# Cross-chunk SSD product moved from fp32 to split float32r matmuls, with its scratch buffers and cross-engine handshakes rearranged

A Trainium2 kernel in raw Bass, reviewed for correctness before it was run.

## The reference

~~~python
import math
import jax, jax.numpy as jnp
from jax import lax
import numpy as np
D_MODEL = 2048
BATCH = 1
SEQ = 256
DEPTH = 2
N_A_LAYERS = DEPTH // 2
N_B_LAYERS = DEPTH - N_A_LAYERS
SSM_EXPAND = 2
D_INNER = SSM_EXPAND * D_MODEL
SSM_HEADDIM = 64
N_SSM_HEADS = D_INNER // SSM_HEADDIM
N_SSM_GROUPS = 8
HEADS_PER_GROUP = N_SSM_HEADS // N_SSM_GROUPS
D_STATE = 128
CONV_W = 4
SSD_CHUNK = 128
GN = N_SSM_GROUPS * D_STATE
CONV_DIM = D_INNER + 2 * GN
D_IN_PROJ = D_INNER + CONV_DIM + N_SSM_HEADS
HEAD_DIM = 64
N_Q_HEADS = D_MODEL // HEAD_DIM
N_KV_HEADS = 8
Q_PER_KV = N_Q_HEADS // N_KV_HEADS
WINDOW = 128
KV_WIDTH = N_KV_HEADS * HEAD_DIM
ROPE_THETA = 10000.0
ATTN_SCALE = 1.0 / math.sqrt(HEAD_DIM)
D_FF = 4 * D_MODEL
DEEPNORM_ALPHA = (2.0 * DEPTH) ** 0.25
DEEPNORM_BETA = (8.0 * DEPTH) ** -0.25
LN_EPS = 1e-5
RMS_EPS = 1e-5
kernel_name = 'yoco_ssd_swa_sink_hybrid'
def _layernorm(x, g, b):
    xf = x.astype(jnp.float32)
    mu = jnp.mean(xf, axis=-1, keepdims=True)
    var = jnp.mean(jnp.square(xf - mu), axis=-1, keepdims=True)
    y = (xf - mu) * lax.rsqrt(var + LN_EPS) * g.astype(jnp.float32) + b.astype(jnp.float32)
    return y.astype(x.dtype)
def _ssd_chunked_scan(xs, dt, A, Bm, Cm):
    bsz, length = xs.shape[0], xs.shape[1]
    n_chunks = length // SSD_CHUNK
    def to_chunks(t):
        return jnp.moveaxis(t.reshape(bsz, n_chunks, SSD_CHUNK, *t.shape[2:]), 1, 0)
    xdt = xs.astype(jnp.float32) * dt[..., None]
    dA = dt * A
    causal = jnp.tril(jnp.ones((SSD_CHUNK, SSD_CHUNK), dtype=bool))
    def step(state, inp):
        xdt_c, dA_c, b_c, c_c = inp
        cs = jnp.cumsum(dA_c, axis=1)
        seg = cs[:, :, None] - cs[:, None, :]
        decay = jnp.exp(jnp.where(causal[None, :, :, None, None], seg, -jnp.inf))
        cb = jnp.einsum('bign,bjgn->bgij', c_c, b_c)
        y_intra = jnp.einsum('bgij,bijgh,bjghp->bighp', cb, decay, xdt_c)
        y_inter = jnp.einsum('bign,bghpn->bighp', c_c, state) * jnp.exp(cs)[..., None]
        to_end = jnp.exp(cs[:, -1:] - cs)
        new_state = (state * jnp.exp(cs[:, -1])[..., None, None]
                     + jnp.einsum('bjgn,bjgh,bjghp->bghpn', b_c, to_end, xdt_c))
        return new_state, y_intra + y_inter
    state0 = jnp.zeros((bsz, N_SSM_GROUPS, HEADS_PER_GROUP, SSM_HEADDIM, D_STATE), jnp.float32)
    _, y = lax.scan(step, state0, (to_chunks(xdt), to_chunks(dA),
                                   to_chunks(Bm.astype(jnp.float32)),
                                   to_chunks(Cm.astype(jnp.float32))))
    return jnp.moveaxis(y, 0, 1).reshape(bsz, length, N_SSM_GROUPS, HEADS_PER_GROUP, SSM_HEADDIM)
def _mamba2_mixer(h, w_in, conv_w, conv_b, dt_bias, A_log, D_skip, norm_w, w_out):
    bsz, length, _ = h.shape
    zxbcdt = h @ w_in
    z = zxbcdt[..., :D_INNER]
    xbc = zxbcdt[..., D_INNER:D_INNER + CONV_DIM]
    dt_raw = zxbcdt[..., D_INNER + CONV_DIM:]
    xbc = lax.conv_general_dilated(
        xbc, conv_w[:, None, :].astype(xbc.dtype), window_strides=(1,),
        padding=[(CONV_W - 1, 0)], dimension_numbers=('NWC', 'WIO', 'NWC'),
        feature_group_count=CONV_DIM)
    xbc = jax.nn.silu(xbc + conv_b)
    xs = xbc[..., :D_INNER].reshape(bsz, length, N_SSM_GROUPS, HEADS_PER_GROUP, SSM_HEADDIM)
    Bm = xbc[..., D_INNER:D_INNER + GN].reshape(bsz, length, N_SSM_GROUPS, D_STATE)
    Cm = xbc[..., D_INNER + GN:].reshape(bsz, length, N_SSM_GROUPS, D_STATE)
    dt = jax.nn.softplus(dt_raw.astype(jnp.float32) + dt_bias.astype(jnp.float32))
    dt = dt.reshape(bsz, length, N_SSM_GROUPS, HEADS_PER_GROUP)
    A = -jnp.exp(A_log.astype(jnp.float32)).reshape(N_SSM_GROUPS, HEADS_PER_GROUP)
    y = _ssd_chunked_scan(xs, dt, A, Bm, Cm)
    y = y + D_skip.astype(jnp.float32).reshape(N_SSM_GROUPS, HEADS_PER_GROUP)[..., None] * xs.astype(jnp.float32)
    y = y.reshape(bsz, length, D_INNER) * jax.nn.silu(z.astype(jnp.float32))
    yg = y.reshape(bsz, length, N_SSM_GROUPS, D_INNER // N_SSM_GROUPS)
    yg = yg * lax.rsqrt(jnp.mean(jnp.square(yg), axis=-1, keepdims=True) + RMS_EPS)
    y = yg.reshape(bsz, length, D_INNER) * norm_w.astype(jnp.float32)
    return y.astype(h.dtype) @ w_out
def _rope_tables(length):
    inv_freq = ROPE_THETA ** (-jnp.arange(0, HEAD_DIM, 2, dtype=jnp.float32) / HEAD_DIM)
    ang = jnp.arange(length, dtype=jnp.float32)[:, None] * inv_freq[None, :]
    return jnp.cos(ang), jnp.sin(ang)
def _rope(t, cos, sin):
    tf = t.astype(jnp.float32)
    t1, t2 = tf[..., :HEAD_DIM // 2], tf[..., HEAD_DIM // 2:]
    c, s = cos[None, :, None, :], sin[None, :, None, :]
    return jnp.concatenate([t1 * c - t2 * s, t2 * c + t1 * s], axis=-1).astype(t.dtype)
def _shared_kv(h, kv_w, cos, sin):
    bsz, length, _ = h.shape
    kv = h @ kv_w
    k = kv[..., :KV_WIDTH].reshape(bsz, length, N_KV_HEADS, HEAD_DIM)
    v = kv[..., KV_WIDTH:].reshape(bsz, length, N_KV_HEADS, HEAD_DIM)
    return _rope(k, cos, sin), v
def _swa_sink_attention(h, w_q, sinks, w_o, k, v, cos, sin):
    bsz, length, _ = h.shape
    n_blocks = length // WINDOW
    q = _rope((h @ w_q).reshape(bsz, length, N_Q_HEADS, HEAD_DIM), cos, sin)
    qb = jnp.moveaxis(q.reshape(bsz, n_blocks, WINDOW, N_KV_HEADS, Q_PER_KV, HEAD_DIM), 1, 0)
    def band(t):
        tp = jnp.pad(t, ((0, 0), (WINDOW, 0), (0, 0), (0, 0)))
        prev = tp[:, :length].reshape(bsz, n_blocks, WINDOW, N_KV_HEADS, HEAD_DIM)
        cur = t.reshape(bsz, n_blocks, WINDOW, N_KV_HEADS, HEAD_DIM)
        return jnp.moveaxis(jnp.concatenate([prev, cur], axis=2), 1, 0)
    kb, vb = band(k), band(v)
    qi = jnp.arange(WINDOW)[:, None]
    kc = jnp.arange(2 * WINDOW)[None, :]
    dist = qi + WINDOW - kc
    in_band = (dist >= 0) & (dist < WINDOW)
    sink = sinks.astype(jnp.float32).reshape(N_KV_HEADS, Q_PER_KV)[None, :, :, None, None]
    def one_block(args):
        q_blk, k_blk, v_blk, blk_idx = args
        s = jnp.einsum('bqkgd,bckd->bkgqc', q_blk, k_blk).astype(jnp.float32) * ATTN_SCALE
        valid = in_band & ((blk_idx > 0) | (kc >= WINDOW))
        s = jnp.where(valid, s, -jnp.inf)
        m = jnp.maximum(jnp.max(s, axis=-1, keepdims=True), sink)
        p = jnp.exp(s - m)
        w = p / (jnp.sum(p, axis=-1, keepdims=True) + jnp.exp(sink - m))
        return jnp.einsum('bkgqc,bckd->bqkgd', w.astype(v_blk.dtype), v_blk)
    o = lax.map(one_block, (qb, kb, vb, jnp.arange(n_blocks)))
    o = jnp.moveaxis(o, 0, 1).reshape(bsz, length, N_Q_HEADS * HEAD_DIM)
    return o @ w_o
def _sqrelu_mlp(h, w1, w2):
    return jnp.square(jax.nn.relu(h @ w1)) @ w2
def setup_inputs(seed: int = 0) -> dict:
    key = jax.random.key(seed)
    ks = jax.random.split(key, 20)
    f32 = jnp.float32
    nrm = lambda k, shape, scale: jax.random.normal(k, shape, f32) * scale
    x = jax.random.normal(ks[0], (BATCH, SEQ, D_MODEL), f32)
    a_w_in = nrm(ks[1], (N_A_LAYERS, D_MODEL, D_IN_PROJ), D_MODEL ** -0.5)
    a_conv_w = nrm(ks[2], (N_A_LAYERS, CONV_W, CONV_DIM), CONV_W ** -0.5)
    a_conv_b = nrm(ks[3], (N_A_LAYERS, CONV_DIM), 0.02)
    dt0 = jnp.exp(jax.random.uniform(ks[4], (N_A_LAYERS, N_SSM_HEADS), f32,
                                     math.log(1e-3), math.log(1e-1)))
    a_dt_bias = dt0 + jnp.log(-jnp.expm1(-dt0))
    a_A_log = jnp.log(jax.random.uniform(ks[5], (N_A_LAYERS, N_SSM_HEADS), f32, 1.0, 16.0))
    a_D = 1.0 + nrm(ks[6], (N_A_LAYERS, N_SSM_HEADS), 0.1)
    a_norm_w = 1.0 + nrm(ks[7], (N_A_LAYERS, D_INNER), 0.02)
    a_w_out = nrm(ks[8], (N_A_LAYERS, D_INNER, D_MODEL), DEEPNORM_BETA * D_INNER ** -0.5)
    kv_w = jnp.concatenate([
        nrm(ks[9], (D_MODEL, KV_WIDTH), D_MODEL ** -0.5),
        nrm(ks[10], (D_MODEL, KV_WIDTH), DEEPNORM_BETA * D_MODEL ** -0.5)], axis=1)
    b_w_q = nrm(ks[11], (N_B_LAYERS, D_MODEL, N_Q_HEADS * HEAD_DIM), D_MODEL ** -0.5)
    b_sinks = nrm(ks[12], (N_B_LAYERS, N_Q_HEADS), 0.5)
    b_w_o = nrm(ks[13], (N_B_LAYERS, N_Q_HEADS * HEAD_DIM, D_MODEL),
                DEEPNORM_BETA * (N_Q_HEADS * HEAD_DIM) ** -0.5)
    mlp_w1 = nrm(ks[14], (DEPTH, D_MODEL, D_FF), DEEPNORM_BETA * D_MODEL ** -0.5)
    mlp_w2 = nrm(ks[15], (DEPTH, D_FF, D_MODEL), DEEPNORM_BETA * D_FF ** -0.5)
    ln_g = 1.0 + nrm(ks[16], (DEPTH, 2, D_MODEL), 0.02)
    ln_b = nrm(ks[17], (DEPTH, 2, D_MODEL), 0.02)
    return {'x': x, 'a_w_in': a_w_in, 'a_conv_w': a_conv_w, 'a_conv_b': a_conv_b,
            'a_dt_bias': a_dt_bias, 'a_A_log': a_A_log, 'a_D': a_D, 'a_norm_w': a_norm_w,
            'a_w_out': a_w_out, 'kv_w': kv_w, 'b_w_q': b_w_q, 'b_sinks': b_sinks,
            'b_w_o': b_w_o, 'mlp_w1': mlp_w1, 'mlp_w2': mlp_w2, 'ln_g': ln_g, 'ln_b': ln_b}
def reference(x, a_w_in, a_conv_w, a_conv_b, a_dt_bias, a_A_log, a_D, a_norm_w, a_w_out,
              kv_w, b_w_q, b_sinks, b_w_o, mlp_w1, mlp_w2, ln_g, ln_b):
    length = x.shape[1]
    cos, sin = _rope_tables(length)
    h = x
    k_shared, v_shared = None, None
    for layer in range(DEPTH):
        if layer < N_A_LAYERS:
            mix = _mamba2_mixer(h, a_w_in[layer], a_conv_w[layer], a_conv_b[layer],
                                a_dt_bias[layer], a_A_log[layer], a_D[layer],
                                a_norm_w[layer], a_w_out[layer])
        else:
            if layer == N_A_LAYERS:
                k_shared, v_shared = _shared_kv(h, kv_w, cos, sin)
            j = layer - N_A_LAYERS
            mix = _swa_sink_attention(h, b_w_q[j], b_sinks[j], b_w_o[j],
                                      k_shared, v_shared, cos, sin)
        h = _layernorm(DEEPNORM_ALPHA * h + mix, ln_g[layer, 0], ln_b[layer, 0])
        h = _layernorm(DEEPNORM_ALPHA * h + _sqrelu_mlp(h, mlp_w1[layer], mlp_w2[layer]),
                       ln_g[layer, 1], ln_b[layer, 1])
    return h
_drawn_inputs = setup_inputs
def setup_inputs(seed=0):
    import zlib
    import numpy as np
    out = dict(_drawn_inputs(seed))
    spreads = {}
    factors = {'a_conv_b': 6.149, 'a_norm_w': 23.728, 'b_sinks': 29.712}
    for name, (base, spread) in spreads.items():
        noise = np.random.default_rng([zlib.crc32(name.encode()), seed]).standard_normal(out[name].shape)
        drawn = base * np.exp(spread * noise) if base else spread * noise
        out[name] = __import__('jax').numpy.asarray(drawn.astype(out[name].dtype))
    for name, factor in factors.items():
        out[name] = (out[name] * factor).astype(out[name].dtype)
    return out
~~~

## The kernel before

This version passed the check below.

Parts that the change does not touch are left out, as marked.

~~~python
from collections import defaultdict
from contextlib import contextmanager
import numpy as np
import concourse.bass as bass
from concourse import mybir
F32 = mybir.dt.float32
F32R = mybir.dt.float32r
ACT = mybir.ActivationFunctionType
ALU = mybir.AluOpType
AX = mybir.AxisListType
P = 128
T = 256
NH = T // P
D = 2048
KT = D // P
DI = 4096
NG = 8
GH = 8
HD = 64
GW = GH * HD
DS = 128
NHD = NG * GH
FF = 8192
KV = 8
QB = 4
WIN = 128
BLK = 512
ALPHA = float((2.0 * 2) ** 0.25)
EPS = 1e-5
SCALE = HD ** -0.5
NEG = -1.0e30
COL_Z, COL_XS, COL_B, COL_C, COL_DT = 0, DI, 2 * DI, 2 * DI + NG * DS, 2 * DI + 2 * NG * DS
CH = 1024
RAW = 4
RING = 8
LEAD = 6
GROUP_CHUNKS = 20
SLAB_CHUNKS = 32
K_ID, K_TRI, K_STRI, K_AMASK, K_COS, K_SIN, K_END = 0, 128, 256, 384, 640, 704, 768
UNITS = [(b, c, j) for b in range(QB) for c in range(2) for j in range(2)]
FILLS = [("q", 1, 6), ("q", 1, 7)] + [("q", nb, c) for nb in (2, 3) for c in range(8)] + [
    ("o", nb, c) for cs in (range(4), range(4, 6)) for nb in (0, 1) for c in cs]
FILLS_OF_UNIT = [2, 2, 2, 2, 2, 2, 2, 2, 2, 2, 2, 1, 1, 2, 2, 2]
OUT_CHUNKS_IN_UNITS = 12
# ... lines 45 to 47 left out
OUTPUT_PIECES = [(h, slice(c, c + BLK)) for h in range(NH) for c in range(0, D, BLK)]
# ... lines 49 to 79 left out
def build(nc, t, out):
    w_hi_done = nc.alloc_semaphore("w_hi_done")
    w_split = nc.alloc_semaphore("w_split")
    w_used = nc.alloc_semaphore("w_used")
    first_hi_done = nc.alloc_semaphore("first_hi_done")
    first_split = nc.alloc_semaphore("first_split")
    zeros_ready = nc.alloc_semaphore("zeros_ready")
    act_hi_done = nc.alloc_semaphore("act_hi_done")
    act_split = nc.alloc_semaphore("act_split")
    o_split = nc.alloc_semaphore("o_split")
    cross_out = nc.alloc_semaphore("cross_out")
    dve_step = nc.alloc_semaphore("dve_step")
    pool_step = nc.alloc_semaphore("pool_step")
    group_sums = nc.alloc_semaphore("group_sums")
    clamped = nc.alloc_semaphore("clamped")
    nab_ready = nc.alloc_semaphore("nab_ready")
    uexp_ready = nc.alloc_semaphore("uexp_ready")
    dt_ready = nc.alloc_semaphore("dt_ready")
    cs_ready = nc.alloc_semaphore("cs_ready")
    cs_turned = nc.alloc_semaphore("cs_turned")
    decayed = nc.alloc_semaphore("decayed")
    conv_done = nc.alloc_semaphore("conv_done")
    tanh_done = nc.alloc_semaphore("tanh_done")
    xT_ready = nc.alloc_semaphore("xT_ready")
    z_tanh_done = nc.alloc_semaphore("z_tanh_done")
    xdt_ready = nc.alloc_semaphore("xdt_ready")
    m_ready = nc.alloc_semaphore("m_ready")
    y_ready = nc.alloc_semaphore("y_ready")
    y_squared = nc.alloc_semaphore("y_squared")
    rstd_ready = nc.alloc_semaphore("rstd_ready")
    y_normed = nc.alloc_semaphore("y_normed")
    yT_done = nc.alloc_semaphore("yT_done")
    mean_var_ready = nc.alloc_semaphore("mean_var_ready")
    normed = [nc.alloc_semaphore(f"h{h}_normed") for h in range(NH)]
    dve_affine = nc.alloc_semaphore("dve_affine")
    act_affine = nc.alloc_semaphore("act_affine")
    half_done = nc.alloc_semaphore("half_done")
    centred = nc.alloc_semaphore("centred")
    res_ready = nc.alloc_semaphore("res_ready")
    f_squared = nc.alloc_semaphore("f_squared")
    ftok_ready = nc.alloc_semaphore("ftok_ready")
    k_turned = nc.alloc_semaphore("k_turned")
    keys_out = nc.alloc_semaphore("keys_out")
    keys_doubled = nc.alloc_semaphore("keys_doubled")
    q_turned = nc.alloc_semaphore("q_turned")
    maxima_ready = nc.alloc_semaphore("maxima_ready")
    exps_ready = nc.alloc_semaphore("exps_ready")
    full = [nc.alloc_semaphore(f"full{b}") for b in range(8)]
    free = [nc.alloc_semaphore(f"free{b}") for b in range(8)]
    output_ready = nc.alloc_semaphore("output_ready")
    loaded = [nc.alloc_semaphore(f"loaded{s}") for s in range(RAW)]
    ident_in = nc.alloc_semaphore("ident_in")
    consts_in = nc.alloc_semaphore("consts_in")
    vectors_in = nc.alloc_semaphore("vectors_in")
    per_head_in = nc.alloc_semaphore("per_head_in")
    x_in = [nc.alloc_semaphore(f"x_in{g}") for g in range(4)]
    dt_summed = nc.alloc_semaphore("dt_summed")
    x_again_in = nc.alloc_semaphore("x_again_in")
    gains_in = nc.alloc_semaphore("gains_in")
    rows_out = nc.alloc_semaphore("rows_out")
    rows_in = nc.alloc_semaphore("rows_in")
    out_done = nc.alloc_semaphore("out_done")
    cs_rows = nc.dram_tensor("cs_rows", (NHD, T), F32).ap()
# ... lines 143 to 178 left out
    small = place("small", [P, 112])
    scr = (at[0] + 31) // 32 * 32
    space = nc.sbuf_usable_end - scr
    def region(start, limit):
        pos = [start]
        def put(name, shape, dtype=F32):
            x = place(name, shape, dtype, pos[0])
            pos[0] += (int(np.prod(shape[1:])) * 4 + 31) // 32 * 32
            assert pos[0] <= limit, (name, pos[0] - limit)
            return x
        return put
    end = nc.sbuf_usable_end
    put = region(res_at, res_at + NH * D * 4)
    em = put("em", [P, NH, GH * P])
    xdt = put("xdt", [P, NH, GW])
    xD = put("xD", [P, NH, GW])
    xin = place("xin", [P, NH, D], F32, res_at)
    put = region(scr, end)
    xT = put("xT", [P, 2, 6, T])
    xpad = put("xpad", [P, 2, 3 + T + 1])
    xh = put("xh", [P, 2, T])
    thb = put("thb", [P, 2, T])
    yb = put("yb", [P, NH, GW])
    zs = put("zs", [P, NH, GW])
    xde = put("xde", [P, GW])
    bcb = put("bcb", [P, 3, P])
    st = put("st", [P, GW])
    put = region(y_at, y_at + KT * 2 * T * 4)
    kst = put("kst", [P, K_END])
    vst = put("vst", [P, 5, P])
    nst = put("nst", [P, P])
    gst = put("gst", [P, 2, P])
    dtb = put("dtb", [P, NHD])
    alg = put("alg", [P, NHD])
    eA = put("eA", [P, NHD])
    dv = put("dv", [P, 12, NH * NHD])
    dth = place("dth", [P, 2, T], F32, y_at + 16 * 1024)
    cst = place("cst", [P, T], F32, y_at + 24 * 1024)
    assert y_at + 16 * 1024 > y_at + 4 * (K_END + 5 * P + P + 2 * P + 3 * NHD + 12 * P)
    act1 = place("act1", [P, KT, 2, T], F32R, scr)
    hf_early = place("hf_early", [P, 2, BLK], F32, y_at + 28 * 1024)
    gb = place("gb", [P, 2, D], F32, scr)
    put = region(scr + 2 * D * 4, end)
    mcross = put("mcross", [P, 2, T])
    fb = put("fb", [P, 2, T])
    fsq = put("fsq", [P, 2, T])
    hf = put("hf", [P, 2, BLK])
    ftok = put("ftok", [P, NH, BLK])
    put = region(scr + 2 * D * 4, end)
    ropeA = put("ropeA", [P, BLK])
    ropeB = put("ropeB", [P, BLK])
    qtok = put("qtok", [P, NH, BLK])
    kz = put("kz", [P, KV, T])
    vtok = place("vtok", [P, NH, BLK], F32, csb_at)
    put = region(scr, scr + 2 * D * 4)
    pb = put("pb", [P, 4, T])
    pT = put("pT", [P, 8, P])
    qT = put("qT", [P, 4, T])
    otok = put("otok", [P, BLK])
    ps = nc.alloc_psum_tensor("ps", [P, 8, BLK], F32)
# ... lines 239 to 243 left out
    def column_chunk(w, r, c, n=BLK):
        rows = CH // n * P
        return w[bass.ds(r, rows), bass.ds(c, n)].rearrange("(k p) n -> p k n", p=P)
    def group_chunks(g, first=False):
        cols = [COL_B + g * DS, COL_C + g * DS] + [COL_XS + g * GW + i * P for i in range(4)]
        if first:
# ... lines 250 to 255 left out
    def slab_chunks(w, row):
        for nb in range(4):
            for r in range(8):
                yield w, row + r * 2 * P, nb * BLK, BLK
    def mlp_chunks(layer, s, first=False):
        if first:
            for r in range(8):
# ... lines 263 to 268 left out
    with block:
        @block.sync
        def _(e):
            C = Counts(e, by_dma)
            n = [0]
            def load(w, r, c, cols, also_next=False, wait=True):
                if wait and C.any(w_split, back=-1 if also_next else 0):
                    e.wait_ge(w_split, C.now(w_split, back=-1 if also_next else 0))
# ... lines 277 to 332 left out
        def _(e):
            C = Counts(e, by_dma)
            def emptied(b):
                if C.any(free[b]):
                    e.wait_ge(free[b], C.now(free[b]))
            def fill(b, counted=True):
                emptied(b)
                C.n[free[b]] += counted
            def chunk():
                s = C.n[w_split] % RING
                e.wait_ge(w_split, C.next(w_split))
                return s
            def row_tile(b, act, ready={}, inside={}, first=False, lo_last=True):
                if 0 in ready:
                    e.wait_ge(act_split, C.next(act_split, ready[0]))
# ... lines 348 to 423 left out
            def slab(act, ready=None, after=None, by_halves=None):
                for nb in range(3 if by_halves else 4):
                    column_block(2 * (nb % 2), act, ready if nb == 0 else None, after if nb == 0 else None)
                if by_halves:
                    column_block_by_halves(2, act, after=((), by_halves))
            def transposes(b, tiles, counted=True):
                fill(b, counted)
                for i, x in enumerate(tiles):
# ... lines 432 to 461 left out
            def dt_sums():
# ... lines 463 to 465 left out
                for c in range(NH):
                    last = e.matmul(ps[:, 4, c * NHD:(c + 1) * NHD], kst[:, K_TRI:K_TRI + P],
                                    dv[:, 11, c * NHD:(c + 1) * NHD], start=True, stop=True)
                last.then_inc(full[4], C.up(full[4]))
                fill(5)
                e.matmul(ps[:, 5, 0:NHD], kst[:, K_STRI:K_STRI + P], dv[:, 11, 0:NHD],
                                       start=True, stop=True).then_inc(full[5], C.up(full[5]))
            def cs_transposes():
                e.wait_ge(cs_ready, C.next(cs_ready))
# ... lines 475 to 478 left out
            def s1(par):
                e.wait_ge(xT_ready, C.now(xT_ready))
                for c in range(NH):
                    transposes(4 + c, [xT[:, par, 2 + i, c * P:(c + 1) * P] for i in range(4)])
                fill(6)
                e.matmul(ps[:, 6, 0:T], xT[:, par, 0, 0:P], xT[:, par, 1, :], start=True, stop=True)
                e.matmul(ps[:, 6, T:T + P], xT[:, par, 0, P:T], xT[:, par, 1, P:T], start=True, stop=True).then_inc(
                    full[6], C.up(full[6]))
            def intra(c, b):
                e.wait_ge(m_ready, C.next(m_ready))
                fill(b)
                for h in range(GH):
                    for a in range(2):
                        last = e.matmul(ps[a * HD:(a + 1) * HD, b, h * HD:(h + 1) * HD],
                                        em[:, c, h * P + a * HD:h * P + (a + 1) * HD],
                                        xdt[:, c, h * HD:(h + 1) * HD], start=True, stop=True)
                last.then_inc(full[b], C.up(full[b]))
            def s4():
                e.wait_ge(xdt_ready, C.next(xdt_ready))
                fill(4)
                e.matmul(ps[:, 4, :], bcb[:, 1, :], xde[:, :], start=True, stop=True).then_inc(full[4], C.up(full[4]))
                intra(0, 5)
            def s4_both():
                s4()
                intra(1, 7)
            def s67():
                for c in range(NH):
                    e.wait_ge(y_normed, C.next(y_normed))
                    transposes(4 + c, [xdt[:, c, i * P:(i + 1) * P] for i in range(4)])
            def first_group():
                row_tile(0, actA, ready={0: 2, 4: 2, 8: 2, 12: 2}, first=True, lo_last=False,
                         inside={2: lambda: x_transposes(2), 7: lambda: x_transposes(3)})
                C.n[xT_ready] += 6
                row_tile(1, actA, inside={8: vector_transposes}, lo_last=False)
                row_tile(4, actA, lo_last=False)
                for i in range(4):
                    row_tile(i % 2, actA, lo_last=i > 0)
# ... lines 516 to 679 left out
        def _(e):
            C = Counts(e, by_dma)
            C.n[w_used] = -1
            def split_weights():
                i = C.n[w_hi_done]
                if i < TOTAL:
                    s, r = i % RING, i % RAW
                    e.wait_ge(loaded[r], C.next(loaded[r]))
                    e.activation(whi[:, s, :], raw[:, r, :], ACT.Copy).then_inc(w_hi_done, C.up(w_hi_done))
            def step():
                C.n[w_used] += 1
# ... lines 691 to 695 left out
            def hi(dst, src):
                e.activation(dst, src, ACT.Copy).then_inc(act_hi_done, C.up(act_hi_done))
            def tiles(b):
                return ps[:, b, :].rearrange("p (t n) -> p t n", n=P)
# ... lines 700 to 704 left out
            def split_first_chunk():
                e.wait_ge(loaded[0], C.next(loaded[0]))
                e.activation(whi[:, 0, 0:BLK], raw[:, 0, 0:BLK], ACT.Copy).then_inc(first_hi_done, C.up(first_hi_done))
                e.activation(whi[:, 0, BLK:CH], raw[:, 0, BLK:CH], ACT.Copy).then_inc(w_hi_done, C.up(w_hi_done))
            x_hi(0)
            split_first_chunk()
# ... lines 711 to 723 left out
            def dt_cross(used):
                e.wait_ge(w_used, used)
                e.activation(dth[:, 0, :], ps[:, 4, T:2 * T], ACT.Copy).then_inc(cross_out, C.up(cross_out))
            def dt_exp():
                C.n[full[5]] += 1
# ... lines 729 to 735 left out
            def dt_cs2():
                e.wait_ge(full[6], C.next(full[6]))
                e.activation(cst[0:NHD, :], ps[0:NHD, 6, 0:T], ACT.Copy).then_inc(free[6], C.up(free[6]))
                e.wait_ge(free[6], C.now(free[6]))
                e.activation(var, ident[:, 0:2], ACT.Copy, scale=0.0).then_inc(cs_turned, C.up(cs_turned))
            def cross(i, used=None):
                if used is None:
                    products()
                else:
                    e.wait_ge(w_used, used)
                e.activation(xpad[:, i % 2, 3:3 + T], ps[:, i % 2, T:2 * T], ACT.Copy).then_inc(
                    cross_out, C.up(cross_out))
            def mlp_cross(i):
                products()
                e.activation(mcross[:, i % 2, :], ps[:, 4 + i % 2, T:2 * T], ACT.Copy).then_inc(
                    cross_out, C.up(cross_out))
            def tanh(i):
                e.wait_ge(conv_done, C.next(conv_done))
                e.activation(thb[:, i % 2, :], xh[:, i % 2, :], ACT.Tanh).then_inc(tanh_done, C.up(tanh_done))
            def z_tanh():
                products()
                for c in range(NH):
                    e.activation(yb[:, c, :], ps[:, 2 + c, :], ACT.Tanh, scale=0.5).then_inc(
                        z_tanh_done, C.up(z_tanh_done))
            def a1():
                C.n[full[6]] += 1
                C.n[free[6]] += 1
            def decay(c, par):
                if c == 0:
                    e.wait_ge(rows_in, C.next(rows_in))
                    e.wait_ge(group_sums, C.next(group_sums))
                for h in range(GH):
                    last = e.activation(em[:, c, h * P:(h + 1) * P], csb[:, h, c * P:(c + 1) * P], ACT.Relu,
                                        bias=csg[:, par, c, h:h + 1], scale=-1.0)
                last.then_inc(clamped, C.up(clamped))
                e.wait_ge(clamped, C.now(clamped))
                e.activation(em[:, c, :], em[:, c, :], ACT.Exp, scale=-1.0).then_inc(decayed, C.up(decayed))
            def square(c):
                e.wait_ge(y_ready, C.next(y_ready))
                e.activation(em[:, c, 0:GW], yb[:, c, :], ACT.Square, accum_out=ss[:, c:c + 1]).then_inc(
                    y_squared, C.up(y_squared))
                if c:
                    C.n[full[7]] += 1
                    C.n[free[7]] += 1
            def scale_y():
                e.wait_ge(rstd_ready, C.next(rstd_ready))
                for c in range(NH):
                    e.activation(xdt[:, c, :], yb[:, c, :], ACT.Copy, scale=rstd[:, c:c + 1]).then_inc(
                        y_normed, C.up(y_normed))
            def first_group():
# ... lines 786 to 819 left out
                    step()
                C.n[full[4]] += 1
                dt_decays()
                step()
                step()
                step()
                dt_cs2()
                step()
            def group(par):
                step()
                z_tanh()
                step()
                step()
                cross(0)
                step()
                tanh(0)
                a1()
                step()
                cross(1)
                decay(0, par)
                step()
                tanh(1)
                step()
                cross(2)
                decay(1, par)
                step()
                tanh(2)
                step()
                cross(3)
                step()
                tanh(3)
                step()
                cross(4)
                step()
                tanh(4)
                square(0)
                step()
                cross(5)
# ... lines 858 to 863 left out
                    step()
            first_group()
            before = dict(C.n)
            group(0)
            with C.loop(3, before, 2):
                group(1)
                group(0)
            def split_y(half, pieces=range(4)):
                act = act1 if half else actA
                for g in pieces:
                    hi(act[:, 4 * g:4 * g + 4, 0, :], yT[:, 16 * half + 4 * g:16 * half + 4 * g + 4, :])
            step()
            split_y(0, range(2))
            z_tanh()
            split_y(0, range(2, 4))
            a1()
            step()
            decay(0, 1)
            step()
            decay(1, 1)
            step()
            step()
            step()
            square(0)
            step()
            square(1)
            scale_y()
            step()
            step()
            e.wait_ge(yT_done, C.next(yT_done))
            split_y(1)
            for _ in range(2 * SLAB_CHUNKS - 9 - 6):
                step()
            C.n[act_split] += 2 * 8
# ... lines 898 to 940 left out
            def ftok_hi(h):
                e.wait_ge(full[6 + h], C.next(full[6 + h]))
                hi(actB[:, 0:4, 0, h * P:(h + 1) * P], tiles(6 + h))
            def mlp_slab(first=False, taken=0):
                for i in range(2 if first else 0, SLAB_CHUNKS):
                    step()
# ... lines 947 to 973 left out
            def kz_out(h):
# ... lines 975 to 980 left out
                if h:
                    e.wait_ge(free[7], C.now(free[7]))
                    e.activation(var, ident[:, 0:2], ACT.Copy, scale=0.0).then_inc(keys_out, C.up(keys_out))
            def qT_out(h):
                e.wait_ge(full[7 - h], C.next(full[7 - h]))
                e.activation(qT[:, :, h * P:(h + 1) * P], tiles(7 - h), ACT.Copy).then_inc(
                    free[7 - h], C.up(free[7 - h]))
            def exps(c):
# ... lines 989 to 999 left out
            def pT_out(c, j):
                e.wait_ge(full[6], C.next(full[6]))
                if by_halves(c, j):
                    n = 4 * (1 + c)
                    e.activation(pT[:, 0:n, 0:HD], ps[:, 6, 0:n * HD].rearrange("p (t n) -> p t n", n=HD), ACT.Copy).then_inc(
                        free[6], C.up(free[6]))
                    C.n[full[7]] += 1
                else:
                    e.activation(pT[:, 0:4, :], tiles(6), ACT.Copy).then_inc(free[6], C.up(free[6]))
            def o_hi(u):
                b, c, _ = UNITS[u]
# ... lines 1011 to 1055 left out
        def _(e):
            C = Counts(e, by_dma)
            C.n[w_used] = -1
            def split_weights():
                i = C.n[w_split]
                if i < TOTAL:
                    s, r = i % RING, i % RAW
                    e.wait_ge(w_hi_done, C.next(w_hi_done))
                    e.tensor_tensor(wlo[:, s, :], raw[:, r, :], whi[:, s, :].bitcast(F32), ALU.subtract).then_inc(
                        w_split, C.up(w_split))
            def step():
# ... lines 1067 to 1070 left out
            def lo(dst, src, hi_part, done=act_split):
                e.wait_ge(act_hi_done, C.next(act_hi_done))
                e.tensor_tensor(dst, src, hi_part.bitcast(F32), ALU.subtract).then_inc(done, C.up(done))
            def tiles(b):
                return ps[:, b, :].rearrange("p (t n) -> p t n", n=P)
            def heads(x, n=GH):
                return x.rearrange("p (h d) -> p h d", h=n)
            def per_head(x, g):
                return x[:, bass.ds(g * GH, GH)].unsqueeze(2).broadcast_to([P, GH, HD])
            def x_lo(g):
                for h in range(NH):
# ... lines 1082 to 1084 left out
                    lo(actA[:, 4 * g:4 * g + 4, 1, tk], tiles(b), actA[:, 4 * g:4 * g + 4, 0, tk])
            e.memset(st[:, 0:P], 0.0).then_inc(zeros_ready, C.up(zeros_ready))
            e.memset(xpad[:, :, 0:3], 0.0)
            def split_first_chunk():
                for cols, hi_done, split in ((slice(0, BLK), first_hi_done, first_split), (slice(BLK, CH), w_hi_done, w_split)):
                    e.wait_ge(hi_done, C.next(hi_done))
                    e.tensor_tensor(wlo[:, 0, cols], raw[:, 0, cols], whi[:, 0, cols].bitcast(F32), ALU.subtract).then_inc(
                        split, C.up(split))
            x_lo(0)
# ... lines 1094 to 1123 left out
            def softplus():
                e.wait_ge(per_head_in, C.next(per_head_in, 3))
                e.wait_ge(full[5], C.next(full[5]))
                e.tensor_tensor(v.rearrange("p (c h) -> p c h", c=NH),
                                ps[:, 5, 0:2 * P].rearrange("p (c n) -> p c n", c=NH)[:, :, NHD:2 * NHD],
                                dtb[:, :].unsqueeze(1).broadcast_to([P, NH, NHD]), ALU.add).then_inc(
                                    free[5], C.up(free[5]))
                e.wait_ge(free[5], C.now(free[5]))
# ... lines 1132 to 1153 left out
                e.scalar_tensor_tensor(
                    dv[:, 11, :].rearrange("p (c h) -> p c h", c=NH), dt[:, :, :], -1.0,
                    eA[:, :].unsqueeze(1).broadcast_to([P, NH, NHD]), ALU.mult, ALU.mult).then_inc(dt_ready, C.up(dt_ready))
            def dt_sums():
                e.wait_ge(full[4], C.next(full[4]))
# ... lines 1159 to 1166 left out
            def conv_sum(i):
                x = i % 2
                e.wait_ge(cross_out, C.next(cross_out))
                e.tensor_tensor(xpad[:, x, 3:3 + T], ps[:, x, 0:T], xpad[:, x, 3:3 + T], ALU.add).then_inc(
                    free[x], C.up(free[x]))
            def conv(i, par, summed=False):
                x = i % 2
                w = [cwg[:, par, i * 5 + k:i * 5 + k + 1] for k in range(5)]
# ... lines 1175 to 1194 left out
                                                                ALU.add, ALU.mult).then_inc(
                                                                    free[2 + c], C.up(free[2 + c]))
            def d1(c, g):
                e.wait_ge(full[4 + c], C.next(full[4 + c]))
                e.tensor_tensor(heads(xdt[:, c, :]), heads(ps[:, 4 + c, :]), per_head(dt[:, c, :], g),
                                                 ALU.mult).then_inc(dve_step, C.up(dve_step))
                e.tensor_tensor(heads(xD[:, c, :]), heads(ps[:, 4 + c, :]), per_head(Dsk, g),
                                                     ALU.mult).then_inc(free[4 + c], C.up(free[4 + c]))
                if c:
                    e.wait_ge(dve_step, C.now(dve_step))
                    e.tensor_tensor(heads(xde[:, :]), heads(xdt[:, 0, :]), per_head(te, g), ALU.mult).then_inc(
                        xdt_ready, C.up(xdt_ready))
            def bc_out():
                e.wait_ge(full[6], C.next(full[6]))
                for c in range(NH):
                    e.tensor_tensor(bcb[:, 2 * c, :], ps[:, 6, 2 * c * P:(2 * c + 1) * P], tri[:, :], ALU.mult)
                e.tensor_copy(bcb[:, 1, :], ps[:, 6, P:2 * P]).then_inc(free[6], C.up(free[6]))
            def d23(c):
                e.wait_ge(decayed, C.next(decayed))
                x = em[:, c, :].rearrange("p (h n) -> p h n", h=GH)
                e.tensor_tensor(x, x, bcb[:, 2 * c, :].unsqueeze(1).broadcast_to([P, GH, P]), ALU.mult).then_inc(
                    m_ready, C.up(m_ready))
            def gate(c):
                e.scalar_tensor_tensor(yb[:, c, :], yb[:, c, :], 0.5, zs[:, c, :], ALU.mult, ALU.mult).then_inc(
                    y_ready, C.up(y_ready))
            def d4():
                e.wait_ge(full[5], C.next(full[5]))
                e.tensor_tensor(yb[:, 0, :], ps[:, 5, :], xD[:, 0, :], ALU.add).then_inc(free[5], C.up(free[5]))
                e.wait_ge(free[5], C.now(free[5]))
                gate(0)
            def d5(g):
                e.wait_ge(full[4], C.next(full[4]))
                e.tensor_tensor(heads(xde[:, :]), heads(ps[:, 4, :]), per_head(ecs, g), ALU.mult).then_inc(
                    free[4], C.up(free[4]))
                e.wait_ge(free[4], C.now(free[4]))
                e.tensor_tensor(xde[:, :], xde[:, :], xD[:, 1, :], ALU.add).then_inc(dve_step, C.up(dve_step))
                e.wait_ge(dve_step, C.now(dve_step))
                e.wait_ge(full[7], C.next(full[7]))
                e.tensor_tensor(yb[:, 1, :], ps[:, 7, :], xde[:, :], ALU.add).then_inc(free[7], C.up(free[7]))
                e.wait_ge(free[7], C.now(free[7]))
                gate(1)
            def d8(c, g):
                e.wait_ge(full[4 + c], C.next(full[4 + c]))
                e.tensor_tensor(
                    yT[:, bass.ds(4 * g, 4), c * P:(c + 1) * P], tiles(4 + c),
                    nw[:, bass.ds(4 * g, 4)].unsqueeze(2).broadcast_to([P, 4, P]), ALU.mult).then_inc(
                        free[4 + c], C.up(free[4 + c]))
            def first_group():
# ... lines 1243 to 1285 left out
            def group(g, par):
                step()
                e.tensor_copy(cwg[:, par, :], cw[:, bass.ds(g * 30, 30)]).then_inc(dve_step, C.up(dve_step))
                e.wait_ge(dve_step, C.now(dve_step))
                step()
                z_out()
                step()
                conv(0, par)
                bc_out()
                step()
                d1(0, g - 1)
                step()
                conv(1, par)
                silu(0, par)
                d1(1, g - 1)
                step()
                d23(0)
                d23(1)
                step()
                conv(2, par)
                silu(1, par)
                step()
                step()
                conv(3, par)
                silu(2, par)
                step()
                d4()
                step()
                conv(4, par)
                silu(3, par)
                step()
                d5(g - 1)
                step()
# ... lines 1319 to 1330 left out
            with C.loop(3, before, 2) as i:
                group(2 * i + 2, 0)
                group(2 * i + 3, 1)
            def split_y(half, after={}):
                act = act1 if half else actA
                for g in range(4):
                    lo(act[:, 4 * g:4 * g + 4, 1, :], yT[:, 16 * half + 4 * g:16 * half + 4 * g + 4, :],
                       act[:, 4 * g:4 * g + 4, 0, :])
                    if g in after:
                        after[g]()
            def add_block(nb, stats=False, first=False):
                products()
                for h in range(NH):
                    add(nb, h, first)
                if stats:
                    for h in range(NH):
                        block_stats(nb, h)
            def add(nb, h, first=False):
                b = 2 * (nb % 2) + h
                r = res[:, h, nb * BLK:(nb + 1) * BLK]
                if first:
                    ins = e.scalar_tensor_tensor(r, r, ALPHA, ps[:, b, :], ALU.mult, ALU.add)
                else:
                    ins = e.tensor_tensor(r, ps[:, b, :], r, ALU.add)
                ins.then_inc(free[b], C.up(free[b]))
            def block_stats(nb, h):
                b = 2 * (nb % 2) + h
                e.wait_ge(free[b], C.now(free[b]))
                e.bn_stats(bst[:, h, nb * 6:(nb + 1) * 6], res[:, h, nb * BLK:(nb + 1) * BLK]).then_inc(
                    dve_step, C.up(dve_step))
            def after_products(f):
                C.n[w_used] += 1
                f()
                C.n[w_used] -= 1
            g7 = NG - 1
            step()
            split_y(0, {1: bc_out})
            z_out()
            d1(0, g7)
            d1(1, g7)
            step()
            d23(0)
            step()
            d23(1)
            step()
            step()
            d4()
            step()
            d5(g7)
            step()
            step()
            d8(0, g7)
            d8(1, g7)
            e.memset(small[:, 95:96], 0.0).then_inc(yT_done, C.up(yT_done))
            step()
            split_y(1)
            e.wait_ge(x_again_in, C.next(x_again_in, 2))
            for i in range(8, 2 * SLAB_CHUNKS - 6):
# ... lines 1389 to 1402 left out
            def affine(l, h, g, buf):
# ... lines 1404 to 1410 left out
                e.wait_ge(dve_affine, C.now(dve_affine))
            def normed_lo(h, g, buf, by_act=True):
                if by_act:
                    C.n[full[4 + g]] += 1
# ... lines 1415 to 1417 left out
            def centre(h):
                e.wait_ge(rstd_ready, C.next(rstd_ready))
                for g in range(4):
                    r = res[:, h, g * BLK:(g + 1) * BLK]
                    e.tensor_scalar(r, r, mvb[:, h, 0:1], rstd[:, h:h + 1], ALU.subtract, ALU.mult).then_inc(
                        normed[h], C.up(normed[h]))
            def norm(l, buf):
# ... lines 1425 to 1464 left out
            def last_norm():
                slab_end = C.now(w_used, back=-7)
                e.wait_ge(gains_in, C.next(gains_in, 2))
                for h in range(NH):
                    half_statistics(h, slab_end)
                    pieces = [cols for hh, cols in OUTPUT_PIECES if hh == h]
                    for cols in pieces:
                        e.scalar_tensor_tensor(res[:, h, cols], res[:, h, cols], mvb[:, h, 0:1], gb[:, 0, cols],
                                               ALU.subtract, ALU.mult).then_inc(centred, C.up(centred))
                    e.wait_ge(rstd_ready, C.next(rstd_ready))
                    e.wait_ge(centred, C.now(centred))
# ... lines 1476 to 1497 left out
            def ftok_lo(h):
                C.n[full[6 + h]] += 1
                lo(actB[:, 0:4, 1, h * P:(h + 1) * P], tiles(6 + h), actB[:, 0:4, 0, h * P:(h + 1) * P])
            def mlp_slab(first=False, final=False):
                for i in range(2 if first else 0, SLAB_CHUNKS):
                    step()
# ... lines 1504 to 1575 left out
            def maxima(b, c, j):
# ... lines 1577 to 1580 left out
                mask = amask[:, 1 - c:2, :].rearrange("p a n -> p (a n)")
                e.tensor_tensor(src, src, mask.unsqueeze(1).unsqueeze(1).broadcast_to([P, 2, 2, w]), ALU.add).then_inc(
                    dve_step, C.up(dve_step))
                e.wait_ge(dve_step, C.now(dve_step))
# ... lines 1585 to 1597 left out
            def output(b, c, j):
                e.wait_ge(full[6], C.next(full[6], 2))
                e.wait_ge(dve_step, C.now(dve_step))
                e.tensor_tensor(
                    otok[:, j * T:(j + 1) * T].rearrange("p (h d) -> p h d", d=HD),
                    ps[:, 6, 0:T].rearrange("p (h d) -> p h d", d=HD),
                    rinv.unsqueeze(2).broadcast_to([P, 4, HD]), ALU.mult).then_inc(free[6], C.up(free[6]))
            def pT_out(c):
                n = 4 * (1 + c)
# ... lines 1607 to 1692 left out
        def _(e):
            C = Counts(e, by_dma)
            def rows(g):
                if g:
                    e.wait_ge(clamped, C.next(clamped, 2))
                e.tensor_copy(csg[:, g % 2, :, :], cs[:, :, g * GH:(g + 1) * GH]).then_inc(group_sums, C.up(group_sums))
                e.dma_start(csb[:, :, :].rearrange("p h n -> p (h n)"),
                            cs_rows[g * GH:(g + 1) * GH, :].rearrange("(a h) n -> a (h n)", a=1).broadcast_to([P, GH * T])
# ... lines 1701 to 1723 left out
            for dst, src in ((dtb, t["dt_bias"]), (alg, t["A_log"]), (Dsk, t["Dskip"])):
                e.dma_start(dst[:, :], src.broadcast_to([P, NHD])).then_inc(per_head_in, C.up(per_head_in))
            for x, value in ((mhalf, -0.5), (per_gw, 1.0 / GW), (epsilon, EPS)):
                e.memset(x, value)
# ... lines 1728 to 1739 left out
            def gains(l):
                for i, src in enumerate((t["ln_g"], t["ln_b"])):
                    e.dma_start(gb[:, i, :], src[l // 2, l % 2:l % 2 + 1, :].broadcast_to([P, D])).then_inc(
                        gains_in, C.up(gains_in))
            norm_rstd()
# ... lines 1745 to 1760 left out
FULLS = {0: {4: 26, 5: 27, 6: 11, 7: 10}, 2: {4: 46, 5: 47, 6: 53, 7: 40}}
TOTAL = 2 + NG * GROUP_CHUNKS + 2 * SLAB_CHUNKS + 8 * 2 * SLAB_CHUNKS + 16 + 32 + 32
# ... lines 1763 to 1776 left out
_INS = ["x", "a_w_in", "a_conv_w", "a_conv_b", "a_dt_bias", "a_A_log", "a_D", "a_norm_w", "a_w_out", "kv_w",
        "b_w_q", "b_sinks", "b_w_o", "mlp_w1", "mlp_w2", "ln_g", "ln_b"]
def kernel(**inputs):
# ... lines 1780 to 1783 left out
    for name in _INS:
        a = np.ascontiguousarray(inputs[name])
        arrays[f"in_{name}"] = a
        ap[name] = nc.dram_tensor(f"in_{name}", a.shape, mybir.dt.from_np(a.dtype), kind="ExternalInput").ap()
    arrays["in_consts"] = constants()
    consts = nc.dram_tensor("in_consts", (P, K_END), F32, kind="ExternalInput").ap()
    out = nc.dram_tensor("out_0", (1, T, D), F32, kind="ExternalOutput").ap()
# ... lines 1791 to 1799 left out
~~~

## The change

The product of the cross-chunk C·B block with the decayed inputs `xde` was one fp32 matmul. It becomes three float32r matmuls (hi·hi, hi·lo, lo·hi), the scheme the kernel already uses for its weights. ScalarE rounds each operand into a high part and VectorE subtracts to get the low part, ordered by three new semaphores. To save SBUF, `xeh` takes the place of the early zero tile `st`, `xel` overwrites `xde`, and `bcb` shrinks to the two masked blocks.

~~~diff
--- before.py
+++ after.py
@@ -103,8 +103,11 @@
     xT_ready = nc.alloc_semaphore("xT_ready")
     z_tanh_done = nc.alloc_semaphore("z_tanh_done")
     xdt_ready = nc.alloc_semaphore("xdt_ready")
     m_ready = nc.alloc_semaphore("m_ready")
+    cb_hi_done = nc.alloc_semaphore("cb_hi_done")
+    xe_hi_done = nc.alloc_semaphore("xe_hi_done")
+    xe_split = nc.alloc_semaphore("xe_split")
     y_ready = nc.alloc_semaphore("y_ready")
     y_squared = nc.alloc_semaphore("y_squared")
     rstd_ready = nc.alloc_semaphore("rstd_ready")
     y_normed = nc.alloc_semaphore("y_normed")
@@ -193,17 +196,21 @@
     xdt = put("xdt", [P, NH, GW])
     xD = put("xD", [P, NH, GW])
     xin = place("xin", [P, NH, D], F32, res_at)
     put = region(scr, end)
+    st = put("st", [P, GW])
+    xeh = place("xeh", [P, GW], F32R, scr)
+    xde = put("xde", [P, GW])
+    xel = place("xel", [P, GW], F32R, scr + GW * 4)
     xT = put("xT", [P, 2, 6, T])
     xpad = put("xpad", [P, 2, 3 + T + 1])
     xh = put("xh", [P, 2, T])
     thb = put("thb", [P, 2, T])
     yb = put("yb", [P, NH, GW])
     zs = put("zs", [P, NH, GW])
-    xde = put("xde", [P, GW])
-    bcb = put("bcb", [P, 3, P])
-    st = put("st", [P, GW])
+    bcb = put("bcb", [P, NH, P])
+    cbh = put("cbh", [P, P], F32R)
+    cbl = put("cbl", [P, P], F32R)
     put = region(y_at, y_at + KT * 2 * T * 4)
     kst = put("kst", [P, K_END])
     vst = put("vst", [P, 5, P])
     nst = put("nst", [P, P])
@@ -493,11 +500,13 @@
                                         em[:, c, h * P + a * HD:h * P + (a + 1) * HD],
                                         xdt[:, c, h * HD:(h + 1) * HD], start=True, stop=True)
                 last.then_inc(full[b], C.up(full[b]))
             def s4():
-                e.wait_ge(xdt_ready, C.next(xdt_ready))
+                e.wait_ge(xe_split, C.next(xe_split))
                 fill(4)
-                e.matmul(ps[:, 4, :], bcb[:, 1, :], xde[:, :], start=True, stop=True).then_inc(full[4], C.up(full[4]))
+                e.matmul(ps[:, 4, :], cbh[:, :], xeh[:, :], start=True, stop=False)
+                e.matmul(ps[:, 4, :], cbh[:, :], xel[:, :], start=False, stop=False)
+                e.matmul(ps[:, 4, :], cbl[:, :], xeh[:, :], start=False, stop=True).then_inc(full[4], C.up(full[4]))
                 intra(0, 5)
             def s4_both():
                 s4()
                 intra(1, 7)
@@ -756,11 +765,15 @@
                 products()
                 for c in range(NH):
                     e.activation(yb[:, c, :], ps[:, 2 + c, :], ACT.Tanh, scale=0.5).then_inc(
                         z_tanh_done, C.up(z_tanh_done))
-            def a1():
-                C.n[full[6]] += 1
+            def cb_hi():
+                e.wait_ge(full[6], C.next(full[6]))
+                e.activation(cbh[:, :], ps[:, 6, P:2 * P], ACT.Copy).then_inc(cb_hi_done, C.up(cb_hi_done))
                 C.n[free[6]] += 1
+            def xe_hi():
+                e.wait_ge(xdt_ready, C.next(xdt_ready))
+                e.activation(xeh[:, :], xde[:, :], ACT.Copy).then_inc(xe_hi_done, C.up(xe_hi_done))
             def decay(c, par):
                 if c == 0:
                     e.wait_ge(rows_in, C.next(rows_in))
                     e.wait_ge(group_sums, C.next(group_sums))
@@ -831,15 +844,16 @@
                 step()
                 step()
                 cross(0)
                 step()
+                cb_hi()
                 tanh(0)
-                a1()
                 step()
                 cross(1)
                 decay(0, par)
                 step()
                 tanh(1)
+                xe_hi()
                 step()
                 cross(2)
                 decay(1, par)
                 step()
@@ -875,11 +889,12 @@
             step()
             split_y(0, range(2))
             z_tanh()
             split_y(0, range(2, 4))
-            a1()
+            cb_hi()
             step()
             decay(0, 1)
+            xe_hi()
             step()
             decay(1, 1)
             step()
             step()
@@ -1206,14 +1221,20 @@
                         xdt_ready, C.up(xdt_ready))
             def bc_out():
                 e.wait_ge(full[6], C.next(full[6]))
                 for c in range(NH):
-                    e.tensor_tensor(bcb[:, 2 * c, :], ps[:, 6, 2 * c * P:(2 * c + 1) * P], tri[:, :], ALU.mult)
-                e.tensor_copy(bcb[:, 1, :], ps[:, 6, P:2 * P]).then_inc(free[6], C.up(free[6]))
+                    e.tensor_tensor(bcb[:, c, :], ps[:, 6, 2 * c * P:(2 * c + 1) * P], tri[:, :], ALU.mult)
+                e.wait_ge(cb_hi_done, C.next(cb_hi_done))
+                e.tensor_tensor(cbl[:, :], ps[:, 6, P:2 * P], cbh[:, :].bitcast(F32), ALU.subtract).then_inc(
+                    free[6], C.up(free[6]))
+            def xe_lo():
+                e.wait_ge(xe_hi_done, C.next(xe_hi_done))
+                e.tensor_tensor(xel[:, :], xde[:, :], xeh[:, :].bitcast(F32), ALU.subtract).then_inc(
+                    xe_split, C.up(xe_split))
             def d23(c):
                 e.wait_ge(decayed, C.next(decayed))
                 x = em[:, c, :].rearrange("p (h n) -> p h n", h=GH)
-                e.tensor_tensor(x, x, bcb[:, 2 * c, :].unsqueeze(1).broadcast_to([P, GH, P]), ALU.mult).then_inc(
+                e.tensor_tensor(x, x, bcb[:, c, :].unsqueeze(1).broadcast_to([P, GH, P]), ALU.mult).then_inc(
                     m_ready, C.up(m_ready))
             def gate(c):
                 e.scalar_tensor_tensor(yb[:, c, :], yb[:, c, :], 0.5, zs[:, c, :], ALU.mult, ALU.mult).then_inc(
                     y_ready, C.up(y_ready))
@@ -1299,8 +1320,9 @@
                 silu(0, par)
                 d1(1, g - 1)
                 step()
                 d23(0)
+                xe_lo()
                 d23(1)
                 step()
                 conv(2, par)
                 silu(1, par)
@@ -1363,14 +1385,15 @@
                 f()
                 C.n[w_used] -= 1
             g7 = NG - 1
             step()
-            split_y(0, {1: bc_out})
+            split_y(0, {3: bc_out})
             z_out()
             d1(0, g7)
             d1(1, g7)
             step()
             d23(0)
+            xe_lo()
             step()
             d23(1)
             step()
             step()
~~~

## The check

The check is the build for the chip, then a run in the instruction-level simulator with its race detector on. The run must end, and the outputs must be finite and agree with the reference within bounds. The ways it can end:

A. it passes
B. a data race: two accesses to the same memory (SBUF, PSUM or DRAM) that nothing orders, a PSUM bank conflict among them
C. a semaphore race: a wait that different increments can meet, or an increment or clear that is not ordered with a wait and can change what the wait sees
D. deadlock or hang: instructions wait on each other for ever, whether the build finds the cycle, the simulator stops, or the run times out
E. NaN or inf turns up in an output or on the way
F. wrong values: finite, but they differ from the reference by more than the check allows
G. a read of memory that was never written or still holds another tile's data, or an access out of bounds
H. the build refuses the kernel: no space, an operand or instruction that the hardware rules do not allow, or a check of the builder such as low-precision accumulation
I. the chip stops the program with an error

## The review, before the run

**PSUM bank 6 (least trusted).** PE `s1` fills it and increments `full[6]`. There are now two independent readers.
- ScalarE `cb_hi` does `e.wait_ge(full[6], C.next(full[6]))` and reads `ps[:, 6, P:2 * P]`.
- VectorE `bc_out` waits on the same `full[6]` and reads columns 0:P and 2P:3P for the two masks. Only then does it reach `e.wait_ge(cb_hi_done, ...)`.

That wait orders ScalarE's read before the `cbl` subtraction alone. The two mask multiplies are unordered against `cb_hi`, on the same bank and all four quadrants.

No other path orders them. ScalarE reaches `cb_hi` after its fourth `step()`, which needs a PE count and a load. VectorE reaches the masks after its third `step()` and `conv(0)`. In the tail, `lo` for g=3 waits on the last `hi`, which precedes `cb_hi`, so that pair is open too.

The columns are disjoint and both accesses are reads, so no data hazard follows by address. However, the Trainium skill's page "PSUM — Partial Sum Buffer" counts a ScalarE read against a VectorE read of one bank and quadrant as a collision, disjoint columns included.

The visible older pairs on one bank run in sequence: `cross` then `conv_sum` through `cross_out`, `hi` then `lo` through `act_hi_done`. The old `a1` read nothing. By rough timing `cb_hi` ends before the masks start, so a check of actual overlap might miss it. A check of ordering would not, if it counts two reads.

**Release of bank 6.** `free[6]` rides on the `cbl` subtraction, after the `cb_hi_done` wait, so both readers finish before PE refills. ScalarE still counts one `full[6]` and one `free[6]` per group. Safe.

**`xde`/`xel`.** `d1(1)` writes `xde` and increments `xdt_ready`; ScalarE reads it and increments `xe_hi_done`; VectorE overwrites it in place, element for element, and increments `xe_split`; PE reads it. `d5` rewrites `xde` only after `full[4]`, which the third matmul increments. Safe.

**`xeh`, `cbh`, `cbl`.** The next `xe_hi` follows the next `xdt_ready`, which follows `d5` and therefore `full[4]`. The next `cb_hi` and `cbl` follow the next `full[6]`, which PE issues after the previous `s4`. PE's single `xe_split` wait covers `cbh` and `cbl` transitively, because VectorE passed `cb_hi_done` earlier. Safe.

**`st` under `xeh`.** The only visible use is the initial zero memset. The PE reader is not shown; if it reads only at the start, it is far ahead of the first `xe_hi`.

**Counts.** Each new semaphore rises once per group: 1 + 3×2 + 1 = 8 on ScalarE and VectorE, against eight `s4` calls. No later increment can precede an earlier wait.

**Deadlock.** `bc_out` now needs ScalarE's fourth step, which VectorE's own fourth `step()` needed next anyway through `w_hi_done`. `xe_lo` needs `xe_hi`, which lies after ScalarE's sixth step and before `decay(1)`; `d23(1)` already waited for the latter. In the tail `xe_hi` follows `decay(0, 1)`, and `bc_out` moved to piece 3, behind ScalarE's last `hi`. No cycle found.

**Space.** The scan region was 32288 bytes and is now 2048+2048+12288+2080+2048+2048+4096+4096+1024+512+512 = 32800. The `kz` region proves 32768, so 32 more bytes are needed. The large buffers total about 168 KiB, and small tables should leave more than that below the usable end. Likely fits, but the allocations are not all shown.

**Layout and numerics.** `d23` and `bc_out` both use `bcb[:, c, :]`. `act1` still overlays the scan region only after `yT_done`. The `start`/`stop` flags form one accumulation group in bank 4, and all four operands are written as F32R. Dropping lo·lo matches the rest of the kernel.

Chances: A 0.37, B 0.49, C 0.02, D 0.03, E 0.01, F 0.02, G 0.01, H 0.04, I 0.01.

Forecast: B

## The result

The version failed with a data race.

~~~text
PsumBankConflict: PSUM bank conflict (core 0): DVE READ(ps) and the earlier Activation READ(ps) both use PSUM bank 6, partitions 0-31, and nothing orders them: the earlier instruction is Activation instruction #66 and engine DVE is only synchronized with Activation instructions through #64. Two engines may not access one 2048-byte PSUM bank within the same 32-partition quadrant at the same time, reads included and whether or not their bytes overlap (here partitions 0-127 on Activation and 0-127 on DVE): the bank is one single-ported RAM per partition and the hardware does not arbitrate. On trn2 the NEFF runs to completion and NRT reports TRAINIUM_NC_ERROR_TYPE_PSUM_COLLISION (NRT_EXEC_COMPLETED_WITH_ERR, code 1004), a colliding read can return corrupted data and a colliding Activation or DVE write is mostly dropped; measured for every pairing of a PE write, an Activation read or write and a DVE read or write in one block, clean across quadrants and across banks. Order the two with a semaphore wait, or put them on different banks. (neuron-cc's scheduler fences such pairs, in a pass concourse does not run; Tile serializes the accesses to each PSUM bank.)
Prior Instruction I-14454 : ACT Activation wait:S[full6]>=4 out=[dt.float32r@cbh_90_set:[[128, 128], [1, 128]]] in=[dt.float32@ps_set+3200:[[4096, 128], [1, 128]], 0, 1, 0] func=ActivationFunctionType.Copy  update:S[cb_hi_done]++1
Current Instruction I-18068 : DVE TensorTensor wait:S[full6]>=4 out=[dt.float32@bcb_89_set:[[256, 128], [1, 128]]] in=[dt.float32@ps_set+3072:[[4096, 128], [1, 128]], dt.float32@tri_57_set:[[128, 128], [1, 128]]] op=AluOpType.mult 
~~~

## The repair

A later version passed the same check. Against the failing version:

~~~diff
--- before.py
+++ after.py
@@ -1215,21 +1215,21 @@
                                                  ALU.mult).then_inc(dve_step, C.up(dve_step))
                 e.tensor_tensor(heads(xD[:, c, :]), heads(ps[:, 4 + c, :]), per_head(Dsk, g),
                                                      ALU.mult).then_inc(free[4 + c], C.up(free[4 + c]))
                 if c:
                     e.wait_ge(dve_step, C.now(dve_step))
                     e.tensor_tensor(heads(xde[:, :]), heads(xdt[:, 0, :]), per_head(te, g), ALU.mult).then_inc(
                         xdt_ready, C.up(xdt_ready))
             def bc_out():
                 e.wait_ge(full[6], C.next(full[6]))
+                e.wait_ge(cb_hi_done, C.next(cb_hi_done))
                 for c in range(NH):
                     e.tensor_tensor(bcb[:, c, :], ps[:, 6, 2 * c * P:(2 * c + 1) * P], tri[:, :], ALU.mult)
-                e.wait_ge(cb_hi_done, C.next(cb_hi_done))
                 e.tensor_tensor(cbl[:, :], ps[:, 6, P:2 * P], cbh[:, :].bitcast(F32), ALU.subtract).then_inc(
                     free[6], C.up(free[6]))
             def xe_lo():
                 e.wait_ge(xe_hi_done, C.next(xe_hi_done))
                 e.tensor_tensor(xel[:, :], xde[:, :], xeh[:, :].bitcast(F32), ALU.subtract).then_inc(
                     xe_split, C.up(xe_split))
             def d23(c):
                 e.wait_ge(decayed, C.next(decayed))
                 x = em[:, c, :].rearrange("p (h n) -> p h n", h=GH)
~~~

## Why

**What changed on bank 6.** Before the change, VectorE alone read the C·B block out of `ps[:, 6, ...]`. Its `bc_out` did the two mask multiplies and a `tensor_copy`, while ScalarE's `a1` only advanced counters. The change turned `a1` into `cb_hi`, which really reads the bank: `e.activation(cbh[:, :], ps[:, 6, P:2 * P], ACT.Copy)`. ScalarE thereby became a second reader of a bank that VectorE still reads.

**What orders the two engines.** Both start from the same event:
- `cb_hi` waits with `e.wait_ge(full[6], C.next(full[6]))`.
- `bc_out` waits with the same expression, then at once multiplies `ps[:, 6, 2 * c * P:(2 * c + 1) * P]` by `tri`.
- Only after both multiplies does `bc_out` execute `e.wait_ge(cb_hi_done, C.next(cb_hi_done))`.

A wait on `full[6]` orders each engine after PE, and does not order the two engines against each other. The wait on `cb_hi_done` stands after the multiplies, so it protects only the `cbl` subtraction.

**The message, read against the code.** Bank 6 starts at element 6 × 512 = 3072.
- The earlier instruction reads `ps_set+3200` into `cbh`. This is column 128, so it is `cb_hi`.
- The current one reads `ps_set+3072` with `tri` into `bcb`. This is the first mask multiply, c = 0.
- Both carry `wait:S[full6]>=4`, so one fill released both.

The columns differ, but both instructions cover partitions 0-127 of one bank, and the rule applies per bank and quadrant, reads included.

The message also says VectorE is synchronized with Activation through #64, while `cb_hi` is #66. In `group`, ScalarE runs `cross(0)`, `step()`, `cb_hi()`. VectorE runs `conv(0, par)` and then `bc_out()`, before its next `step()`. If #64 is `cross(0)`, whose `cross_out` VectorE waits for, and #65 is the weight split issued by the step, the gap of two follows. In the tail, the last `hi` directly precedes `cb_hi`, which would give a gap of one. The body of `group` is therefore the better fit, though this is an inference.

**The repair.** It moves one line: the wait on `cb_hi_done` now stands directly after the wait on `full[6]`, above the loop over `c`. `cb_hi_done` is incremented by the ScalarE read itself, so it rises when that read is complete. Every read of the bank in `bc_out` then follows it. This cures the fault, because the two reads are now truly ordered. The tail calls the same function and is covered too.

The move adds no count: one increment and one wait per fill, as before. It adds no new dependency for `bc_out` as a whole either, since `bc_out` already had to pass that wait before it could release `free[6]`. The cost is that the masks start after ScalarE's copy.

The rest of the change is untouched by the repair: the three matmuls, `xeh` and `xel`, the overlay on `st`, and the smaller `bcb`. The later version passed with all of it in place, so none of it caused the failure.

**Not settled.** The evidence does not show whether the two reads would have overlapped in time. Whether the pair in the tail would have been reported on its own was not run.

## On a chip

It can do harm on a chip. The Trainium skill's page "PSUM — Partial Sum Buffer" reports ScalarE-read against VectorE-read on one bank and quadrant, disjoint columns included, as a hardware collision: the run completes with status 1004 and the colliding reads mostly return wrong data, here `cbh` or a masked block in `bcb`. The harm needs the two reads to overlap in time, and nothing shown says how often these two would.

## The review in hindsight

The forecast was right, with the right pair of accesses. The deciding step was to note that the wait on `cb_hi_done` "orders ScalarE's read before the `cbl` subtraction alone", and then to look for any other path between the two engines by comparing their step positions. That comparison (fourth step on ScalarE, third on VectorE) agrees with the message's gap between #64 and #66.

One real weakness is the hedge. The review left 0.37 on a pass and wrote that "By rough timing `cb_hi` ends before the masks start, so a check of actual overlap might miss it". The tool's complaint is that "nothing orders them", so timing did not matter. The page the review itself cited already counted read against read as a collision, and the absence of an ordering line was established in the code.

## What to carry to other kernels

When a change gives a PSUM bank a second reading engine, list every access of both engines to that bank and find the semaphore between each pair, even where both only read and the columns are disjoint. Two engines that wait on the same producer's semaphore are not ordered with each other by that wait. A handshake that sits just before the one instruction needing the data does not cover the earlier accesses to the same bank; put the wait ahead of the waiting engine's first access to the bank, and check that the other engine's increment covers its last access there and does not itself depend on anything now behind the wait.
